# A change to a kernel

A Trainium2 kernel in raw Bass. Each change is traced through the code before it is run; then its result is given, and at the end why.

## The inputs

From the reference program:

~~~python
D_MODEL = 2048
BATCH = 1
SEQ = 256
DEPTH = 1
DEC_BATCH = 8
DEC_SEQ = 8
PAST_LEN = 256
PAGE_SIZE = 128
F32 = jnp.float32
N_META = 16
RMS_EPS = 1e-6
M_H = 4
M_DK = 128
M_DV = 256
M_CHUNK = 64
F_BIAS_INIT = 3.0
A_H = 8
A_DH = 128
IDX_H = 16
IDX_D = 64
TOPK_MAX = 256
Q_BLOCK = 128
REL_BUCKETS = 32
REL_MAX_DIST = 128
PEER_H = 8
PEER_DQ = 256
N_KEYS = 128
N_EXPERTS = N_KEYS * N_KEYS
PEER_TOPK = 16
PEER_BLOCK = 128
IN_SPLITS = (M_H * M_DK, M_H * M_DK, M_H * M_DV, M_H * M_DV, M_H, M_H,
             A_H * A_DH, A_H * A_DH, A_H * A_DH, IDX_H * IDX_D, IDX_D, IDX_H)
P_IN = sum(IN_SPLITS)
MIX = M_H * M_DV + A_H * A_DH
kernel_name = 'mlstm_dsa_peer_hybrid_step'
_drawn_inputs = setup_inputs
def setup_inputs(seed: int = 0) -> dict:
    key = jax.random.key(seed)
    ks = jax.random.split(key, 24)
    n_pages = PAST_LEN // PAGE_SIZE
    n_used = DEC_BATCH * n_pages
    n_pool = n_used + max(1, n_used // 4)
    def nrm(k, shape, s):
        return jax.random.normal(k, shape, F32) * s
    page_table = jax.random.permutation(ks[8], n_pool)[:n_used].reshape(DEC_BATCH, n_pages).astype(jnp.int32)
    return {
        'x_prompt': nrm(ks[0], (BATCH, SEQ, D_MODEL), 1.0),
        'x_sample': nrm(ks[1], (DEC_BATCH, DEC_SEQ, D_MODEL), 1.0),
        'cache_k': nrm(ks[2], (DEPTH, n_pool, PAGE_SIZE, A_H, A_DH), 1.0),
        'cache_v': nrm(ks[3], (DEPTH, n_pool, PAGE_SIZE, A_H, A_DH), 1.0),
        'cache_kidx': nrm(ks[4], (DEPTH, n_pool, PAGE_SIZE, IDX_D), 1.0),
        'state_C': nrm(ks[5], (DEPTH, DEC_BATCH, M_H, M_DK, M_DV), 0.1),
        'state_n': nrm(ks[6], (DEPTH, DEC_BATCH, M_H, M_DK), 0.1),
        'state_m': nrm(ks[7], (DEPTH, DEC_BATCH, M_H), 1.0),
        'page_table': page_table,
        'meta_tokens': nrm(ks[9], (N_META, D_MODEL), 1.0),
        'rel_bias': nrm(ks[10], (REL_BUCKETS, A_H), 0.5),
        'final_norm_g': 1.0 + nrm(ks[11], (D_MODEL,), 0.02),
        'norm1_g': 1.0 + nrm(ks[12], (DEPTH, D_MODEL), 0.02),
        'w_in': nrm(ks[13], (DEPTH, D_MODEL, P_IN), D_MODEL ** -0.5),
        'b_i': nrm(ks[14], (DEPTH, M_H), 0.1),
        'b_f': F_BIAS_INIT + nrm(ks[15], (DEPTH, M_H), 0.1),
        'mh_norm_g': 1.0 + nrm(ks[16], (DEPTH, M_H * M_DV), 0.02),
        'w_out': nrm(ks[17], (DEPTH, MIX, D_MODEL), MIX ** -0.5),
        'norm2_g': 1.0 + nrm(ks[18], (DEPTH, D_MODEL), 0.02),
        'peer_wq': nrm(ks[19], (DEPTH, D_MODEL, PEER_H * PEER_DQ), D_MODEL ** -0.5),
        'peer_k1': nrm(ks[20], (DEPTH, PEER_H, N_KEYS, PEER_DQ // 2), (PEER_DQ // 2) ** -0.5),
        'peer_k2': nrm(ks[21], (DEPTH, PEER_H, N_KEYS, PEER_DQ // 2), (PEER_DQ // 2) ** -0.5),
        'peer_u': nrm(ks[22], (DEPTH, N_EXPERTS, D_MODEL), D_MODEL ** -0.5),
        'peer_v': nrm(ks[23], (DEPTH, N_EXPERTS, D_MODEL), PEER_H ** -0.5),
    }
def setup_inputs(seed=0):
    import zlib
    import numpy as np
    out = dict(_drawn_inputs(seed))
    spreads = {}
    factors = {'final_norm_g': 8.423, 'b_f': 8.0, 'mh_norm_g': 3.107, 'norm2_g': 3.274}
    for name, (base, spread) in spreads.items():
        noise = np.random.default_rng([zlib.crc32(name.encode()), seed]).standard_normal(out[name].shape)
        drawn = base * np.exp(spread * noise) if base else spread * noise
        out[name] = __import__('jax').numpy.asarray(drawn.astype(out[name].dtype))
    for name, factor in factors.items():
        out[name] = (out[name] * factor).astype(out[name].dtype)
    return out
~~~

## The kernel

This version passes the check below. Parts that the changes do not touch are left out, as marked.

~~~python
from contextlib import ExitStack
import numpy as np
import concourse.bass as bass
from concourse import mybir
ALU = mybir.AluOpType
ACT = mybir.ActivationFunctionType
F32 = mybir.dt.float32
I32 = mybir.dt.int32
U32 = mybir.dt.uint32
FR = mybir.dt.float32r
AX_X = mybir.AxisListType.X
P = 128
D = 2048
KC = D // P
META, SEQ, SB, ST = 16, 256, 8, 8
TP = META + SEQ
TS = SB * ST
T = TP + TS
N = SEQ + TS
MH, DK, DV = 4, 128, 256
AH, DH = 8, 128
IH, ID = 16, 64
TOPK_P = 64
PAST, PAGE = 256, 128
TOPK_S = (PAST + ST) // 4
KS = PAST + ST
NK = 128
PH, PK = 8, 16
BUCKETS = 32
EPS = 1e-6
NEG = -1.0e30
GONE = -3.0e38
C_MQ, C_MK, C_MV, C_MO = 0, 512, 1024, 2048
C_IG, C_FG = 3072, 3076
C_AQ, C_AK, C_AV, C_IQ, C_IK, C_IW = 3080, 4104, 5128, 6152, 7176, 7240
J_MQ, J_MK, J_MV, J_MO, J_AQ, J_AK, J_AV, J_IQ = 0, 4, 8, 16, 24, 32, 40, 48
NJ = 56
NAT = [(0, 128), (128, 128), (256, 16), (TP, TS)]
XTILES = [(0, 128), (128, 128), (256, 80)]
NTILES = [(0, 128), (128, 128), (256, 64)]
BTW = 400
RW = 528
NG, ND, NW = 4, 4, 6
HD = 1024
HSTEPS = 6
POINTS_B = 2 * KC + 3 + 4 + 2 * KC + 1 + 8
LD = 256
SMALL_LOADS = 11
SM_W = (128, 80)
SM = 208
def bucket_of(rel):
    rel = np.maximum(rel, 0)
    half = BUCKETS // 2
    nf = np.maximum(rel, 1).astype(np.float32)
    scale = np.float32(np.log(128 / half))
    large = half + (np.log(nf / np.float32(half)).astype(np.float32) / scale * np.float32(BUCKETS - half)).astype(np.int32)
    return np.where(rel < half, rel, np.minimum(large, BUCKETS - 1))
def constants():
# ... lines 59 to 62 left out
    out["iota"] = np.tile(np.arange(P), (P, 1))
# ... lines 64 to 74 left out
    out["same_t"] = (p % ST)[:, None] == np.tile(np.arange(ST), SB)[None]
# ... lines 76 to 81 left out
    at, packed, col = {}, [], 0
    for name, a in out.items():
        at[name] = (col, a.shape)
# ... lines 85 to 87 left out
def plan_jobs():
    jobs = []
# ... lines 90 to 100 left out
        jobs += [("sR", h), ("sW", h), ("sS", h), ("sN", h), ("sT", h)]
        jobs += [("sC", h, b) for b in range(SB)]
    jobs += [("nout",)]
    jobs += [("bt", h) for h in range(AH)] + [("bs",)]
    for i in range(2):
        jobs += [("ix", i, h) for h in range(IH)]
        for h in range(AH + 1):
            jobs += [("aL", i, h)] if h < AH else []
            jobs += [("aP", i, h - 1), ("aO", i, h - 1)] if h else []
    jobs += [("wrep",)]
    jobs += [("sI", b) for b in range(SB)] + [("sScore",)]
    jobs = [(key, n % 8) for n, key in enumerate(jobs)]
    lane = 0
    for q in range(SB + 2):
        for key, at_ in (("sL", q), ("sP", q - 1)):
# ... lines 116 to 131 left out
def build(nc, a, o, consts, const_at):
    JOB, HOME, TURN = plan_jobs()
    ctx = ExitStack()
    base = 16512
    def at(name, offset, shape, dt=F32):
        return nc.alloc_sbuf_tensor_at(name, shape, dt, offset=base + offset, align_bytes=4)
    def sem(name):
        return ctx.enter_context(nc.semaphore(name))
    UV_DR = a["peer_uv"]
    ROUNDS = [PH * PK, PH * PK, PH * PK // 2]
    FIRST = [0, PH * PK, 2 * PH * PK]
    TOTAL = sum(ROUNDS)
    COLS = [P, P, TS]
    def tile_of(r):
        t = 0 if r < FIRST[1] else 1 if r < FIRST[2] else 2
        return t, r - FIRST[t]
    def rounds_by(point):
        return min(point, POINTS_B) * 3 // 2 + max(0, point - POINTS_B)
    def tail_sync(sp, out):
        def half_read(r):
            part, row = r // (2 * KC), r % (2 * KC)
            key = ("wo", "wq")[part % 2]
            k, f = (row // 2, row % 2) if part < 2 else (row % KC, row // KC)
            if k == KC - 1:
                take(sp, (key, 0 if part < 2 else 2, 2 * f + 1))
            else:
                sp.wait_ge(S["wk_used"], (2 * KC - 2) * part + row - (f if part >= 2 else 0) + 1)
        def weight_rows(w, part):
            for row in range(2 * KC):
                r = 2 * KC * part + row
                k, f = (row // 2, row % 2) if part < 2 else (row % KC, row // KC)
                if r >= NW:
                    half_read(r - NW)
                sp.dma_start(wk[r % NW][:], w[P * k:P * k + P, HD * f:HD * f + HD]).then_inc(wk_in[r % NW], 16)
        def broadcast(dst, src, done):
            sp.dma_start(dst[:], bass.AP(tensor=src.tensor, offset=src.offset, ap=[[0, P], [1, D]])).then_inc(S[done], 16)
        xp, xs = a["x_prompt"][0], a["x_sample"].rearrange("b t d -> (b t) d")
        yp, ys = o["y_prompt"][0], o["y_sample"].rearrange("b t d -> (b t) d")
        evacuated(sp, ("sT2",))
        for t in range(2):
            sp.dma_start(h1[t][:], xp[P * t:P * t + P]).then_inc(S["xr_in"], 16)
        for n in range(2):
            sp.dma_start(h1[2][TS * n:TS * n + TS, :], xs).then_inc(S["xr_in"], 16)
        broadcast(g2, a["norm2_g"][0], "g2_in")
        sp.dma_start(kT12[:], a["keys"].rearrange("d (n k) -> d n k", n=2 * PH)).then_inc(S["keys_in"], 16)
        weight_rows(a["w_out"][0], 0)
        weight_rows(a["peer_wq"][0], 1)
        broadcast(gf, a["final_norm_g"], "gf_in")
        weight_rows(a["w_out"][0], 2)
        weight_rows(a["peer_wq"][0], 3)
        for t in range(3):
            sp.wait_ge(S["y_done"], t + 1)
            out(yp[P * t:P * t + P] if t < 2 else ys, h1[t][0:COLS[t], :])
    def tail_tensor(pe, open_bank, close, flip):
        def add_rows(r):
            t, j = tile_of(r)
# ... lines 188 to 200 left out
            mm.then_inc(S["acc_done"], 1)
        def product(part, lhs, beside):
            key = ("wo", "wq")[part % 2]
            if part < 2:
                outs = [open_bank((key, 0, d)) for d in range(4)]
                for k in range(KC):
                    for d in range(4):
                        r = 2 * KC * part + 2 * k + d // 2
                        pe.wait_ge(wk_in[r % NW], 16 * (r // NW + 1))
                        mm = pe.matmul(outs[d][:], lhs[0][:, k, :], wk[r % NW][:, 512 * (d % 2):512 * (d % 2) + 512], start=(k == 0), stop=(k == KC - 1))
                        if k == KC - 1:
# ... lines 212 to 215 left out
            for f in range(2):
                outs = [[open_bank((key, t, 2 * f + d)) for d in range(2)] for t in (1, 2)]
                for k in range(KC):
                    r = 2 * KC * part + KC * f + k
                    pe.wait_ge(wk_in[r % NW], 16 * (r // NW + 1))
                    for n in range(2):
                        for d in range(2):
# ... lines 223 to 265 left out
        def beside():
            point[0] += 1
            while done[0] < rounds_by(point[0]) - 1:
                add_rows(done[0])
                done[0] += 1
# ... lines 271 to 274 left out
    def tail_scalar(act, link):
        def exp_gate(t, h):
            act.wait_ge(S["best_done"], PH * t + h + 1)
            nc.scalar.activation(gate[t][:, h, :], gate[t][:, h, :], ACT.Exp, accum_out=gsum[t][:, h:h + 1]).then_inc(S["gate_exp"], 1)
        def row_squares(t):
            w = COLS[t]
            act.wait_ge(S["acc_done"], FIRST[t] + ROUNDS[t])
            for d in range(4):
                ins = nc.scalar.activation(h1[t][0:w, 512 * d:512 * d + 512], accs[t][d][0:w, :], ACT.Square, accum_out=ssq[0:w, d:d + 1])
            ins.then_inc(S["sums_sq"], 1)
        def row_root(t):
            w = COLS[t]
            act.wait_ge(S["sums_ms"], t + 1)
            nc.scalar.activation(ssq[0:w, 0:1], ssq[0:w, 0:1], ACT.Sqrt).then_inc(S["sums_rms"], 1)
        def one_gelu(r):
            t, j = tile_of(r)
            act.wait_ge(S["dot_done"], r + 1)
            nc.scalar.activation(dots[t % 2][:, j:j + 1], dots[t % 2][:, j:j + 1], ACT.Gelu).then_inc(S["gelu_done"], 1)
            if t and j == 0:
                row_squares(t - 1)
            if t and j == 1:
                row_root(t - 1)
        def evacuate(key, dst):
            b = take(act, key)
            give(nc.scalar.copy(dst, b[:] if len(dst.shape) == 2 else b[:].rearrange("p (n w) -> p n w", n=4)), key)
        def project(g, beside):
            tiles = ((0,), (1, 2))[g]
            def squares_of(t, d):
                evacuated(act, ("wo", t, d))
                part = slice(512 * d, 512 * d + 512)
                return nc.scalar.activation(x2n[t][:, part], h1[t][:, part], ACT.Square, accum_out=nst[t][:, d:d + 1])
# ... lines 306 to 353 left out
        def beside():
            point[0] += 1
            while done[0] < min(rounds_by(point[0]), TOTAL):
                one_gelu(done[0])
                done[0] += 1
            if point[0] in gate_at:
                exp_gate(*gate_at[point[0]])
# ... lines 361 to 381 left out
        def top_pair(tops, places, src):
            link(nc.vector.max(tops[:, 0:8], src))
            link(nc.vector.max_index(places[:, 0:8], tops[:, 0:8], src))
        def next_pair(tops, places, src):
            link(nc.vector.match_replace(src, tops[:, 0:8], src, GONE))
            link(nc.vector.max(tops[:, 8:16], src))
            link(nc.vector.max_index(places[:, 8:16], tops[:, 8:16], src))
        def key_of(n):
            link(nc.vector.tensor_tensor(equal[:], rows3(placef[:, n, :]), cols3(iota[:, 0:PK]), ALU.is_equal))
            link(nc.vector.tensor_tensor(equal[:], equal[:], cols3(bestf[:, n, :]), ALU.mult))
            link(nc.vector.tensor_reduce(slot[:, n, :], equal[:], AX_X, ALU.add))
# ... lines 393 to 416 left out
        def halves():
            dve.wait_ge(S["e_done"], PH * 3)
            flat = gate[2][:].rearrange("p h k -> p (h k)")
            for n in range(2):
                half = slice(TS * n, TS * n + TS)
                link(nc.vector.tensor_copy(gate2[half, :], flat[half, half]))
                ins = nc.vector.tensor_copy(expert2[half, :], expert[2][half, half])
            ins.then_inc(S["c_rows"], 1)
        def diagonal(r):
            t, j = tile_of(r)
            weight = gate[t][:].rearrange("p h k -> p (h k)") if t < 2 else gate2[:]
            src = ident if t < 2 else ident2[:]
            dve.wait_ge(S["gelu_done"], r + 1)
            if r >= ND:
                dve.wait_ge(S["acc_done"], r - ND + 1)
            nc.vector.tensor_scalar(diag[r % ND][:, 0:COLS[t]], src, dots[t % 2][:, j:j + 1], weight[:, j:j + 1], ALU.mult, ALU.mult).then_inc(S["diag_done"], 1)
        def row_mean(t):
            w = COLS[t]
            dve.wait_ge(S["sums_sq"], t + 1)
            link(nc.vector.tensor_reduce(yst[0:w, 0:1], ssq[0:w, 0:4], AX_X, ALU.add))
            nc.vector.tensor_scalar(ssq[0:w, 0:1], yst[0:w, 0:1], 1.0 / D, EPS, ALU.mult, ALU.add).then_inc(S["sums_ms"], 1)
        def row_out(t):
            w = COLS[t]
            dve.wait_ge(S["sums_rms"], t + 1)
            link(nc.vector.reciprocal(yst[0:w, 1:2], ssq[0:w, 0:1]))
            dve.wait_ge(S["gf_in"], 16)
            for d in range(4):
                part = slice(512 * d, 512 * d + 512)
                ins = nc.vector.scalar_tensor_tensor(h1[t][0:w, part], accs[t][d][0:w, :], yst[0:w, 1:2], gf[0:w, part], ALU.mult, ALU.mult)
            ins.then_inc(S["y_done"], 1)
        def one_dot(r):
            t, j = tile_of(r)
            dve.wait_ge(row_in[r % NG], 16 * (r // NG + 1))
            u = rows_in[r % NG][:, 0:D]
            nc.vector.tensor_tensor_reduce(u, u, x2n[t][:], 1.0, 0.0, ALU.mult, ALU.add, dots[t % 2][:, j:j + 1]).then_inc(S["dot_done"], 1)
        def row_work(r):
            t, j = tile_of(r)
            if t and j == 1:
                row_mean(t - 1)
            if t and j == 2:
                row_out(t - 1)
        def project(g, beside):
            tiles = ((0,), (1, 2))[g]
            def add_input(t, d):
                part = slice(512 * d, 512 * d + 512)
                b = take(dve, ("wo", t, d))
                give(nc.vector.tensor_tensor(h1[t][:, part], h1[t][:, part], b[:], ALU.add), ("wo", t, d))
# ... lines 464 to 528 left out
    with ctx:
# ... lines 530 to 536 left out
        PR = 29696
        CH = T * 4
        projT = at("projT", PR, [P, NJ, T])
        xnat = at("xnat", PR, [P, 3, D])
        WR = PR + NJ * CH
# ... lines 542 to 545 left out
        mix = (mixA, mixB, mixC)
        NR = WR + 33024 + KC * CH
        mv_nat = at("mv_nat", NR, [P, 4, MH, DV + 1])
        av_nat = at("av_nat", NR + 16448, [P, 4, AH * DH])
# ... lines 550 to 558 left out
        CS = NR + 41024
        c1 = at("c1", CS, [P, const_at["bucket_hot"][0] - NC0])
        def const(name):
            c, shape = const_at[name]
            return c1[0:shape[0], c - NC0:c - NC0 + shape[1]]
# ... lines 564 to 582 left out
        st = at("st", cc + 400, [P, 8])
# ... lines 584 to 592 left out
        ML = PR + J_MV * CH
# ... lines 594 to 598 left out
        AV = PR + J_AV * CH
        qz = at("qz", AV, [P, SB * (TS + ST)])
        kwz = at("kwz", AV + 2304, [TS, SB, DK])
        MX = WR + 33024
# ... lines 603 to 606 left out
        bt = at("bt", WR, [P, AH, BTW])
        bt_raw = at("bt_raw", NR, [P, AH, BTW])
        bs_raw = at("bs_raw", NR + 12800, [AH * ST, KS])
        score = at("score", AV, [P, TP])
        keep = at("keep", AV + 1088, [P, TP])
        top8 = at("top8", AV + 2176, [P, 8])
        relu = [at(f"relu{s}", AV + 2208 + s * 1088, [P, TP]) for s in range(3)]
        logit = [at(f"logit{s}", AV + 5472 + s * 1088, [P, TP]) for s in range(2)]
        probT = [at(f"probT{s}", AV + 7648 + s * 1536, [P, 3, P]) for s in range(2)]
        SI = PR + 16384
        iqz = at("iqz", SI, [P, SB, P])
        kiT = at("kiT", SI + 4096, [P, SB, KS])
        reluS = at("reluS", NR + 8448, [P, SB, KS])
        wz = at("wz", SI + 12544, [P, SB * (TS + ST)])
        kT = [at(f"kT{s}", o_, [P, AH, KS]) for s, o_ in enumerate((NR, WR + 12800))]
        pz = at("pz", NR + 16896, [P, 3, AH, 2 * TS - ST])
        vpage = [at(f"vpage{s}", PR + s * 8192, [P, 2, AH * DH]) for s in range(2)]
        vnew = [at(f"vnew{s}", NR + 32832 + s * 4096, [ST, AH * DH]) for s in range(2)]
        qpad = at("qpad", AV, [P, SB, AH * (TS + ST)])
        SW = PR + J_AQ * CH
        scoreS = at("scoreS", SW, [TS, KS])
# ... lines 628 to 637 left out
        TK = 124928
# ... lines 639 to 666 left out
        bank = [ctx.enter_context(nc.psum_tensor(f"bank{i}", [P, 512], F32)) for i in range(8)]
        accs = [bank[4:8], bank[0:4], bank[4:8]]
        rb_dram = nc.dram_tensor("rb_dram", (AH, RW), F32).ap()
        bank_free = [sem(f"bank_free{i}") for i in range(8)]
        mm_ready = sem("mm_ready")
        S = {n: sem(n) for n in (
# ... lines 673 to 686 left out
        def take(eng, key):
            eng.wait_ge(mm_ready, JOB[key] + 1)
            return bank[HOME[key]]
        def give(ins, key):
            return ins.then_inc(bank_free[HOME[key]], 1)
        def evacuated(eng, key):
            eng.wait_ge(bank_free[HOME[key]], TURN[key] + 1)
        def banks_idle(eng, key, which=range(8)):
            for b in which:
                n = sum(1 for k in JOB if HOME[k] == b and JOB[k] <= JOB[key])
                if n > 0:
                    eng.wait_ge(bank_free[b], n)
# ... lines 699 to 703 left out
        scale_a = float(DH) ** -0.5
# ... lines 705 to 708 left out
        def _(sp):
            def out(dst, src):
                outs_sent[0] += 1
                sp.dma_start(dst, src).then_inc(S["out_sent"], 16)
            def load_weights(n):
                w, col, iters = w_parts[n]
                with sp.Fori(0, iters) as i:
                    for s in range(2):
                        sp.wait_ge(S["proj_mm"], (i + w_first[n]) * 4 + 2 * (s + 1))
                        src = w.rearrange("(k p) n -> p k n", p=P)[:, :, bass.ds(i * (2 * LD) + (col + LD * s), LD)]
                        sp.dma_start(wring[s][:], src).then_inc(S[f"w_in{s}"], 16)
            sp.dma_start(c0[:], consts[:, 0:NC0]).then_inc(S["const_in"], 16)
            xp, xs, mt = a["x_prompt"][0], a["x_sample"].rearrange("b t d -> (b t) d"), a["meta_tokens"]
            sp.dma_start(xnat[0:META, 0, :], mt).then_inc(S["x_in"], 16)
            sp.dma_start(xnat[META:P, 0, :], xp[0:P - META]).then_inc(S["x_in"], 16)
            sp.dma_start(xnat[:, 1, :], xp[P - META:2 * P - META]).then_inc(S["x_in"], 16)
            sp.dma_start(xnat[0:META, 2, :], xp[2 * P - META:SEQ]).then_inc(S["x_in"], 16)
            sp.dma_start(xnat[META:META + TS, 2, :], xs).then_inc(S["x_in"], 16)
            for r, g in ((0, a["norm1_g"][0]), (16, a["norm2_g"][0]), (32, a["final_norm_g"])):
                sp.dma_start(grow[r:r + KC, :], g.rearrange("(k p) -> k p", p=P)).then_inc(S["small_in"], 16)
# ... lines 729 to 731 left out
            sp.dma_start(bf[:], a["b_f"].rearrange("a h -> h a")).then_inc(S["small_in"], 16)
            sp.dma_start(m0[:], a["state_m"][0].rearrange("b h -> h b"), allow_slow_non_contiguous=True).then_inc(S["small_in"], 16)
            sp.dma_start(pages[:], a["page_table"].rearrange("b g -> (b g)").rearrange("(a n) -> a n", a=1)).then_inc(S["small_in"], 16)
            sp.dma_start(nrow[:], a["state_n"][0].rearrange("b h d -> (b h) d")).then_inc(S["small_in"], 16)
# ... lines 736 to 743 left out
            def rows_out(name, i, c=None):
                c0_, w_ = NAT[i]
                if i < 3:
                    dst = o[f"{name}_prompt"][0, 0]
                    dst = dst.rearrange("t h d -> t (h d)") if name != "kidx" else dst
                    dst = dst[c0_:c0_ + w_]
                else:
                    dst = o[f"{name}_sample"][0].rearrange("b t h d -> (b t) (h d)") if name != "kidx" \
                        else o[f"{name}_sample"][0].rearrange("b t d -> (b t) d")
                if c is not None:
                    dst = dst[:, c:c + 512]
                return dst
# ... lines 756 to 758 left out
            for i, (_, w_) in enumerate(NAT):
                evacuated(sp, ("nat", i, 3))
                evacuated(sp, ("nat", i, 2))
                sp.dma_start(rows_out("v", i), av_nat[0:w_, i, :]).then_inc(S["v_sent"], 16)
                for q in (4, 5):
                    evacuated(sp, ("nat", i, q))
# ... lines 765 to 770 left out
            def load_C(h):
                s = h % 2
                sp.dma_start(C0[s][:, :, 0:DV], a["state_C"][0][:, h].rearrange("b k v -> k b v")).then_inc(S[f"c_in{s}"], 16)
# ... lines 774 to 778 left out
            for h in range(MH):
# ... lines 780 to 782 left out
                if h + 2 < MH:
                    sp.wait_ge(S[f"c_sent{s}"], 16 * (h // 2 + 1))
                    sp.wait_ge(S["nsa_done"], h + 1)
                    load_C(h + 2)
            sp.dma_start(o["m_prompt"][0].rearrange("a h -> h a"), mrow[:, TP - 1:TP], allow_slow_non_contiguous=True).then_inc(S["m_sent"], 16)
            sp.dma_start(o["m_sample"][0].rearrange("b h -> h b"),
                         mrow[:, TP:T].rearrange("h (b t) -> h b t", t=ST)[:, :, ST - 1], allow_slow_non_contiguous=True).then_inc(S["m_sent"], 16)
            evacuated(sp, ("nout",))
            out(o["n_prompt"][0, 0], nrow[0:MH, :])
# ... lines 792 to 801 left out
            page = [sp.value_load(pages[0:1, n:n + 1], min_val=0, max_val=a["cache_v"].shape[1] - 1) for n in range(2 * SB)]
            def load_keys(b):
                for g in range(2):
                    sp.dma_start(kT[b % 2][:, :, P * g:P * g + P], a["keys_t"][page[2 * b + g]]).then_inc(S[f"k_in{b % 2}"], 16)
            def load_values(b):
                for g in range(2):
                    sp.dma_start(vpage[b % 2][:, g, :], a["cache_v"][0, page[2 * b + g]].rearrange("t h d -> t (h d)")).then_inc(S[f"v_in{b % 2}"], 16)
                sp.dma_start(vnew[b % 2][:], av_nat[ST * b:ST * b + ST, 3, :]).then_inc(S[f"v_in{b % 2}"], 16)
            for b in range(SB):
                for g in range(2):
                    sp.dma_start(kiT[:, b, P * g:P * g + P], a["kidx_t"][page[2 * b + g]]).then_inc(S["ki_in"], 16)
            sp.wait_ge(S["m_sent"], 32)
            evacuated(sp, ("bs",))
            load_keys(0)
            load_keys(1)
            evacuated(sp, ("aO", 1, AH - 1))
            load_values(0)
            load_values(1)
            for b in range(2, SB):
                take(sp, ("sL", b - 2))
                load_keys(b)
                sp.wait_ge(S["sO_done"], b - 1)
                load_values(b)
            tail_sync(sp, out)
            sp.wait_ge(S["out_sent"], 16 * outs_sent[0])
        @block.tensor
        def _(pe):
            def open_bank(key):
                if TURN[key]:
                    pe.wait_ge(bank_free[HOME[key]], TURN[key])
                return bank[HOME[key]]
            def close(mm):
                mm.then_inc(mm_ready, 1)
            def flip(out_, in_, rows):
                return pe.transpose(out_, in_, ident[0:rows, 0:rows])
            def norm_sum(key, turn, width, squares_):
                b = open_bank(key)
                for c in range(KC):
                    pe.wait_ge(S["square"], KC * turn + c + 1)
                    mm = pe.matmul(b[:, 0:width], ones, squares_[c % 2][:, 0:width], start=(c == 0), stop=(c == KC - 1))
                    if c < KC - 1:
                        mm.then_inc(S["square_used"], 1)
                close(mm)
            def weight_loop(n, rhs):
                first, iters, width = w_first[n], w_parts[n][2], T
                with pe.Fori(0, iters) as i:
                    for s in range(2):
                        for c in range(2):
                            dst_ = bank[2 * s + c][:, 0:width]
                            pe.wait_ge(S["w_lo"], i * 4 + (split_from[n] + 2 * s + c + 1))
                            pe.wait_ge(S["proj_lo" if s == 0 else "proj_hi"], (i + first) * 2 + (c + 1))
                            for k in range(KC):
                                pe.matmul(dst_, wh[n][c][:, k, :], rhs[0][:, k, :], start=(k == 0), stop=False)
# ... lines 855 to 857 left out
            def loop_read(n):
                done = 2 + 2 * (w_first[n] + w_parts[n][2])
                pe.wait_ge(S["proj_lo"], done)
                pe.wait_ge(S["proj_hi"], done)
# ... lines 862 to 973 left out
            for i in range(2):
                t0 = META + P * i
                for h in range(IH):
                    e = ID * (h % 2)
                    b = open_bank(("ix", i, h))
                    close(pe.matmul(b[:, 0:TP], projT[e:e + ID, J_IQ + h // 2, t0:t0 + P], ikT[e:e + ID, 0:TP], start=True, stop=True))
                for h in range(AH + 1):
                    if h < AH:
                        b = open_bank(("aL", i, h))
                        close(pe.matmul(b[:, 0:TP], projT[:, J_AQ + h, t0:t0 + P], projT[:, J_AK + h, 0:TP], start=True, stop=True))
                    if h >= 1:
                        k = i * AH + h - 1
                        b = open_bank(("aP", i, h - 1))
                        pe.wait_ge(S["prob_done"], k + 1)
                        for j in range(3):
                            c, w = NAT[j]
                            mm = flip(b[0:w, j * P:(j + 1) * P], logit[k % 2][:, c:c + w], P)
                        close(mm)
                        b = open_bank(("aO", i, h - 1))
                        evacuated(pe, ("aP", i, h - 1))
                        for j in range(3):
                            w = NAT[j][1]
                            mm = pe.matmul(b[:, 0:P], av_nat[0:w, j, DH * (h - 1):DH * h], probT[k % 2][0:w, j, :], start=(j == 0), stop=(j == 2))
                        close(mm)
            close(pe.matmul(open_bank(("wrep",))[:, 0:TS], const("spread_h"), iwT[:, TP:T], start=True, stop=True))
            pe.wait_ge(S["ki_in"], 16 * 2 * SB)
            pe.wait_ge(S["iqz_done"], 1)
            for q in range(SB):
                close(pe.matmul(open_bank(("sI", q))[:, 0:KS], iqz[:, q, :], kiT[:, q, :], start=True, stop=True))
# ... lines 1003 to 1053 left out
        def _(act):
            steps = [0]
            def link(ins):
                steps[0] += 1
                ins.then_inc(S["act_step"], 1)
                act.wait_ge(S["act_step"], steps[0])
            def square_all(turn, src, squares_, ready):
                for c in range(KC):
                    ready(c)
                    if c >= 2:
                        act.wait_ge(S["square_used"], (KC - 1) * turn + c - 1)
                    nc.scalar.activation(squares_[c % 2][:, 0:src.shape[2]], src[:, c, :], ACT.Square).then_inc(S["square"], 1)
            def root(key, turn, width):
                evacuated(act, key)
                nc.scalar.activation(rnorm[:, 0:width], rnorm[:, 0:width], ACT.Sqrt).then_inc(S["rnorm_sqrt"], 1)
            def loop_copy(n, dst):
                first, iters, width = w_first[n], w_parts[n][2], dst.shape[2]
                def high(i, c):
                    if c % 2 == 0:
                        act.wait_ge(S[f"w_in{c // 2}"], (i + (first + 1)) * 16)
                    act.wait_ge(S["proj_mm"], (i + first) * 4 + (c + 3))
                    nc.scalar.copy(wh[n][c % 2][:], wring[c // 2][:, :, P * (c % 2):P * (c % 2) + P]).then_inc(S["w_hi"], 1)
                with act.Fori(0, iters) as i:
                    high(i, 0)
# ... lines 1078 to 1088 left out
            def x_ready(c):
                if c % 4 == 0:
                    for i in range(3):
                        evacuated(act, ("x", i, c // 4))
            square_all(0, xT, squares, x_ready)
            root(("norm1",), 0, T)
            for k in range(KC):
                act.wait_ge(S["xn_done"], k + 1)
                nc.scalar.copy(xnh[:, k, :], xnT[:, k, :]).then_inc(S["xnh_done"], 1)
            loop_copy(0, projT[:, 0:J_AQ, :])
            loop_copy(1, projT[:, J_AQ:NJ, :])
            act.wait_ge(S["ws_in"], 16)
            for n in range(2):
                act.wait_ge(S["proj_mm"], 4 + 4 * 13 + 3 + n)
                nc.scalar.copy(wh[0][n][:, :, 0:SM_W[n]], wring[0][:, :, P * n:P * n + SM_W[n]]).then_inc(S["ws_hi"], 1)
            b = take(act, ("ik",))
            give(nc.scalar.copy(ikT[:], b[:, 0:T]), ("ik",))
# ... lines 1106 to 1111 left out
            link(nc.scalar.activation(tmp[:], tmp[:], ACT.Exp, scale=-1.0))
            nc.scalar.activation(tmp[:], tmp[:], ACT.Ln, bias=1.0).then_inc(S["gates_ln"], 1)
            b = take(act, ("natki",))
            for i, (_, w) in enumerate(NAT):
# ... lines 1116 to 1125 left out
            nc.scalar.activation(erow[:], mrow[:], ACT.Exp, scale=-1.0)
            nc.scalar.activation(wrow[:, TP:T], wrow[:, TP:T], ACT.Exp).then_inc(S["rows_exp"], 1)
            for h in range(MH):
                evacuated(act, ("mR", h))
                nc.scalar.activation(decay[:, 0:2, :], decay[:, 0:2, :], ACT.Exp)
                nc.scalar.activation(decay[0:META, 2, :], decay[0:META, 2, :], ACT.Exp).then_inc(S["decay_done"], 1)
                for i in range(2):
                    act.wait_ge(S["ssq"], 2 * h + i + 1)
                    nc.scalar.activation(st[:, 4 + i:5 + i], st[:, 4 + i:5 + i], ACT.Sqrt).then_inc(S["rms"], 1)
            for h in range(MH):
                evacuated(act, ("sR", h))
                nc.scalar.activation(decay[0:TS, 0, 0:TS], decay[0:TS, 0, 0:TS], ACT.Exp).then_inc(S["decay_done"], 1)
                act.wait_ge(S["ssq"], 2 * MH + h + 1)
                nc.scalar.activation(st[0:TS, 4:5], st[0:TS, 4:5], ACT.Sqrt).then_inc(S["rms"], 1)
            for i in range(2):
                for h in range(IH):
                    k = i * IH + h
                    if k >= 3:
                        act.wait_ge(S["relu_used"], k - 2)
                    b = take(act, ("ix", i, h))
                    if k == 0:
                        evacuated(act, ("nout",))
                    give(nc.scalar.activation(relu[k % 3][:], b[:, 0:TP], ACT.Relu), ("ix", i, h))
                for h in range(AH):
                    k = i * AH + h
                    act.wait_ge(S["logit_done"], k + 1)
                    nc.scalar.activation(logit[k % 2][:], logit[k % 2][:], ACT.Exp, bias=st[:, k % 2:k % 2 + 1],
                                         accum_out=st[:, 2 + k % 2:3 + k % 2]).then_inc(S["exp_done"], 1)
                    b = take(act, ("aP", i, h))
                    nc.scalar.copy(probT[k % 2][:, 0:2, :], b[:, 0:2 * P].rearrange("p (n w) -> p n w", n=2))
                    give(nc.scalar.copy(probT[k % 2][0:META, 2, :], b[0:META, 2 * P:3 * P]), ("aP", i, h))
                    b = take(act, ("aO", i, h))
                    give(nc.scalar.copy(mix[i][:, AH + h, :], b[:, 0:P]), ("aO", i, h))
            for q in range(SB):
                b = take(act, ("sI", q))
                give(nc.scalar.activation(reluS[:, q, :], b[:, 0:KS], ACT.Relu), ("sI", q))
            act.wait_ge(S["pz_zero"], 1)
            for q in range(SB + 1):
                if q < SB:
                    act.wait_ge(S["logitS_done"], q + 1)
                    nc.scalar.activation(logitS[q % 2][:], logitS[q % 2][:], ACT.Exp, bias=stS[:, q % 2:q % 2 + 1],
                                         accum_out=stS[:, 2 + q % 2:3 + q % 2]).then_inc(S["expS_done"], 1)
                if q:
                    n = q - 1
# ... lines 1170 to 1181 left out
        def _(pool):
# ... lines 1183 to 1191 left out
            for n in range(2):
# ... lines 1193 to 1197 left out
                pool.wait_ge(S["iqz_half"], n + 1)
            nc.gpsimd.tensor_copy(kiT[:, :, PAST:KS], ikT[:, TP:T].rearrange("p (b t) -> p b t", t=ST)).then_inc(S["iqz_done"], 1)
            pool.wait_ge(S["attn_done"], 1)
            nc.gpsimd.memset(pz[:], 0.0).then_inc(S["pz_zero"], 1)
# ... lines 1202 to 1206 left out
            for q in range(SB):
                if q >= 2:
                    take(pool, ("sL", q - 2))
                nc.gpsimd.tensor_copy(kT[q % 2][:, :, PAST:KS], projT[:, J_AK:J_AK + AH, TP + ST * q:TP + ST * q + ST]).then_inc(S["knew_done"], 1)
            tail_pool(pool)
        @block.vector
        def _(dve):
            steps = [0]
            def link(ins):
                steps[0] += 1
                ins.then_inc(S["vec_step"], 1)
                dve.wait_ge(S["vec_step"], steps[0])
            def mean(key, turn, width):
                b = take(dve, key)
                give(nc.vector.tensor_scalar(rnorm[:, 0:width], b[:, 0:width], 1.0 / D, EPS, ALU.mult, ALU.add), key)
                dve.wait_ge(S["rnorm_sqrt"], turn + 1)
                nc.vector.reciprocal(rnorm[:, 0:width], rnorm[:, 0:width]).then_inc(S["rnorm_done"], 1)
                dve.wait_ge(S["rnorm_done"], turn + 1)
            def loop_copy(n, dst):
                first, iters, width = w_first[n], w_parts[n][2], dst.shape[2]
                def low(i, c):
                    dve.wait_ge(S["w_hi"], i * 4 + (split_from[n] + c + 1))
                    part = slice(P * (c % 2), P * (c % 2) + P)
                    nc.vector.tensor_tensor(wl[c // 2][:, :, part], wring[c // 2][:, :, part], wh[n][c % 2][:].bitcast(F32), ALU.subtract)\
                        .then_inc(S["w_lo"], 1)
                def copy_last(i, c):
                    dve.wait_ge(S["proj_mm"], (i + (first - 1)) * 4 + (5 + c))
                    nc.vector.tensor_copy(dst[:, bass.ds(i * 4 + (c - 4), 1), :], bank[c][:, 0:width].rearrange("p (a t) -> p a t", a=1))\
                        .then_inc(S["proj_hi"], 1)
# ... lines 1236 to 1306 left out
                give(nc.vector.tensor_copy(brow[:, n * (RW // 2):(n + 1) * (RW // 2)], b[0:AH, 0:RW // 2]), ("bias", n))
            def head_output(b, rows_, i, e, turn, key, ht):
# ... lines 1309 to 1318 left out
                link(nc.vector.reciprocal(s0, s2))
                nc.vector.tensor_scalar(ht[0:rows_, :], ht[0:rows_, :], s0, None, ALU.mult).then_inc(S["hn"], 1)
            def mix_in(b, h, width, col, key):
                for c in range(2):
                    ins = nc.vector.scalar_tensor_tensor(mix[col // P][:, 2 * h + c, :], b[:, c * width:(c + 1) * width], gcol[:, 48 + 2 * h + c:49 + 2 * h + c],
                                                         projT[:, J_MO + 2 * h + c, META + col:META + col + width], ALU.mult, ALU.mult)
                give(ins, key)
# ... lines 1326 to 1394 left out
                give(nc.vector.tensor_copy(bt[:, h, :], b[:, 0:BTW]), ("bt", h))
            b = take(dve, ("bs",))
            give(nc.vector.tensor_copy(biasS[:], b[0:AH * ST, 0:KS]), ("bs",))
            for i in range(2):
# ... lines 1399 to 1411 left out
                    link(nc.vector.match_replace(score[:], top8[:], score[:], GONE))
                link(nc.vector.tensor_scalar(keep[:], score[:], -2.0e38, NEG, ALU.is_gt, ALU.mult))
                link(nc.vector.tensor_tensor(keep[:], keep[:], causal, ALU.add))
                for h in range(AH + 1):
                    if h < AH:
                        k = i * AH + h
                        if k >= 2:
                            take(dve, ("aP", (k - 2) // AH, (k - 2) % AH))
                        b = take(dve, ("aL", i, h))
                        give(nc.vector.scalar_tensor_tensor(logit[k % 2][:], b[:, 0:TP], scale_a, bt[:, h, P - P * i:P - P * i + TP], ALU.mult, ALU.add), ("aL", i, h))
                        evacuated(dve, ("aL", i, h))
                        link(nc.vector.tensor_tensor(logit[k % 2][:], logit[k % 2][:], keep[:], ALU.add))
                        nc.vector.tensor_reduce(st[:, k % 2:k % 2 + 1], logit[k % 2][:], AX_X, ALU.max, negate=True).then_inc(S["logit_done"], 1)
                    if h:
                        k = i * AH + h - 1
                        dve.wait_ge(S["exp_done"], k + 1)
                        link(nc.vector.reciprocal(st[:, 4 + k % 2:5 + k % 2], st[:, 2 + k % 2:3 + k % 2]))
                        nc.vector.tensor_scalar(logit[k % 2][:], logit[k % 2][:], st[:, 4 + k % 2:5 + k % 2], None, ALU.mult).then_inc(S["prob_done"], 1)
            dve.wait_ge(S["iqz_zero"], 1)
            b = take(dve, ("wrep",))
            give(nc.vector.tensor_tensor(n_block(wz), b[:, 0:TS].rearrange("p (b t) -> p b t", t=ST),
                                         const("same_t").rearrange("p (b t) -> p b t", t=ST), ALU.mult), ("wrep",))
            take(dve, ("aO", 1, AH - 1))
            evacuated(dve, ("wrep",))
# ... lines 1436 to 1449 left out
            link(nc.vector.tensor_scalar(keepS[:], scoreS[:], -2.0e38, NEG, ALU.is_gt, ALU.mult))
            nc.vector.tensor_tensor(keepS[:], keepS[:], const("causal_s"), ALU.add).then_inc(S["keepS_done"], 1)
            for q in range(SB + 1):
                if q < SB:
# ... lines 1454 to 1456 left out
                    give(nc.vector.scalar_tensor_tensor(logitS[q % 2][:], b[0:AH * ST, 0:KS], scale_a, biasS[:], ALU.mult, ALU.add), ("sL", q))
                    evacuated(dve, ("sL", q))
                    nc.vector.tensor_reduce(stS[:, q % 2:q % 2 + 1], logitS[q % 2][:], AX_X, ALU.max, negate=True).then_inc(S["logitS_done"], 1)
                if q:
                    n = q - 1
# ... lines 1462 to 1465 left out
INS = ["x_prompt", "x_sample", "cache_k", "cache_v", "cache_kidx", "state_C", "state_n", "state_m", "page_table",
       "meta_tokens", "rel_bias", "final_norm_g", "norm1_g", "w_in", "b_i", "b_f", "mh_norm_g", "w_out", "norm2_g",
       "peer_wq", "peer_k1", "peer_k2", "peer_u", "peer_v"]
OUTS = [("y_prompt", (1, SEQ, D)), ("y_sample", (SB, ST, D)),
# ... lines 1470 to 1473 left out
def kernel(**inputs):
# ... lines 1475 to 1478 left out
    for name in INS:
# ... lines 1480 to 1483 left out
        a[name] = nc.dram_tensor(f"in_{name}", arrays[f"in_{name}"].shape, dt, kind="ExternalInput").ap()
    for name, shape in OUTS:
        o[name] = nc.dram_tensor(f"out_{name}", shape, F32, kind="ExternalOutput").ap()
# ... lines 1487 to 1493 left out
    a["w_small"] = nc.dram_tensor("in_w_small", small.shape, F32, kind="ExternalInput").ap()
    arrays["in_peer_uv"] = np.concatenate([arrays.pop("in_peer_u")[0], arrays.pop("in_peer_v")[0]], 1)
    a["peer_uv"] = nc.dram_tensor("in_peer_uv", arrays["in_peer_uv"].shape, F32, kind="ExternalInput").ap()
# ... lines 1497 to 1499 left out
    for name in ("keys_t", "kidx_t"):
        a[name] = nc.dram_tensor(f"in_{name}", arrays[f"in_{name}"].shape, F32, kind="ExternalInput").ap()
    keys = np.stack([arrays.pop("in_peer_k1")[0], arrays.pop("in_peer_k2")[0]], 1)
    arrays["in_keys"] = np.ascontiguousarray(keys.transpose(3, 0, 1, 2).reshape(P, 2 * PH * NK))
    a["keys"] = nc.dram_tensor("in_keys", arrays["in_keys"].shape, F32, kind="ExternalInput").ap()
    const_at, packed = constants()
    arrays["in_constants"] = packed
    consts = nc.dram_tensor("in_constants", packed.shape, F32, kind="ExternalInput").ap()
# ... lines 1508 to 1511 left out
~~~

## The check

Each version is built for the chip and then run in the instruction-level simulator with its race detector on. The run must end, and the outputs must be finite and agree with the reference within bounds. A version can fail by a data race, a semaphore race, a deadlock, NaN or inf, wrong values, a read of memory that it has not written, or a refusal by the build. The simulator fills memory that was never written with NaN and refuses most reads of bytes that still belong to an earlier tile.

## Change 1, to the kernel above

~~~diff
--- before.py
+++ after.py
@@ -104,9 +104,10 @@
     jobs += [("bt", h) for h in range(AH)] + [("bs",)]
     for i in range(2):
         jobs += [("ix", i, h) for h in range(IH)]
-        for h in range(AH + 1):
+        for h in range(AH + 2):
             jobs += [("aL", i, h)] if h < AH else []
-            jobs += [("aP", i, h - 1), ("aO", i, h - 1)] if h else []
+            jobs += [("aP", i, h - 1)] if 1 <= h <= AH else []
+            jobs += [("aO", i, h - 2)] if h >= 2 else []
     jobs += [("wrep",)]
     jobs += [("sI", b) for b in range(SB)] + [("sScore",)]
     jobs = [(key, n % 8) for n, key in enumerate(jobs)]
@@ -156,8 +157,8 @@
                 take(sp, (key, 0 if part < 2 else 2, 2 * f + 1))
             else:
                 sp.wait_ge(S["wk_used"], (2 * KC - 2) * part + row - (f if part >= 2 else 0) + 1)
-        def weight_rows(w, part):
-            for row in range(2 * KC):
+        def weight_rows(w, part, rows_=range(2 * KC)):
+            for row in rows_:
                 r = 2 * KC * part + row
                 k, f = (row // 2, row % 2) if part < 2 else (row % KC, row // KC)
                 if r >= NW:
@@ -165,6 +166,8 @@
                 sp.dma_start(wk[r % NW][:], w[P * k:P * k + P, HD * f:HD * f + HD]).then_inc(wk_in[r % NW], 16)
         def broadcast(dst, src, done):
             sp.dma_start(dst[:], bass.AP(tensor=src.tensor, offset=src.offset, ap=[[0, P], [1, D]])).then_inc(S[done], 16)
+        sp.wait_ge(S["iqz_done"], 1)
+        weight_rows(a["w_out"][0], 0, range(NW))
         xp, xs = a["x_prompt"][0], a["x_sample"].rearrange("b t d -> (b t) d")
         yp, ys = o["y_prompt"][0], o["y_sample"].rearrange("b t d -> (b t) d")
         evacuated(sp, ("sT2",))
@@ -174,7 +177,7 @@
             sp.dma_start(h1[2][TS * n:TS * n + TS, :], xs).then_inc(S["xr_in"], 16)
         broadcast(g2, a["norm2_g"][0], "g2_in")
         sp.dma_start(kT12[:], a["keys"].rearrange("d (n k) -> d n k", n=2 * PH)).then_inc(S["keys_in"], 16)
-        weight_rows(a["w_out"][0], 0)
+        weight_rows(a["w_out"][0], 0, range(NW, 2 * KC))
         weight_rows(a["peer_wq"][0], 1)
         broadcast(gf, a["final_norm_g"], "gf_in")
         weight_rows(a["w_out"][0], 2)
@@ -611,14 +614,14 @@
         keep = at("keep", AV + 1088, [P, TP])
         top8 = at("top8", AV + 2176, [P, 8])
         relu = [at(f"relu{s}", AV + 2208 + s * 1088, [P, TP]) for s in range(3)]
-        logit = [at(f"logit{s}", AV + 5472 + s * 1088, [P, TP]) for s in range(2)]
+        logit = [at(f"logit{s}", o_, [P, TP]) for s, o_ in enumerate((AV + 5472, AV + 6560, ML))]
         probT = [at(f"probT{s}", AV + 7648 + s * 1536, [P, 3, P]) for s in range(2)]
         SI = PR + 16384
         iqz = at("iqz", SI, [P, SB, P])
         kiT = at("kiT", SI + 4096, [P, SB, KS])
         reluS = at("reluS", NR + 8448, [P, SB, KS])
         wz = at("wz", SI + 12544, [P, SB * (TS + ST)])
-        kT = [at(f"kT{s}", o_, [P, AH, KS]) for s, o_ in enumerate((NR, WR + 12800))]
+        kT = [at(f"kT{s}", o_, [P, AH, KS]) for s, o_ in enumerate((NR, 8192))]
         pz = at("pz", NR + 16896, [P, 3, AH, 2 * TS - ST])
         vpage = [at(f"vpage{s}", PR + s * 8192, [P, 2, AH * DH]) for s in range(2)]
         vnew = [at(f"vnew{s}", NR + 32832 + s * 4096, [ST, AH * DH]) for s in range(2)]
@@ -810,16 +813,18 @@
             for b in range(SB):
                 for g in range(2):
                     sp.dma_start(kiT[:, b, P * g:P * g + P], a["kidx_t"][page[2 * b + g]]).then_inc(S["ki_in"], 16)
-            sp.wait_ge(S["m_sent"], 32)
             evacuated(sp, ("bs",))
             load_keys(0)
             load_keys(1)
             evacuated(sp, ("aO", 1, AH - 1))
             load_values(0)
             load_values(1)
+            take(sp, ("sL", 0))
+            load_keys(2)
             for b in range(2, SB):
-                take(sp, ("sL", b - 2))
-                load_keys(b)
+                if b + 1 < SB:
+                    take(sp, ("sL", b - 1))
+                    load_keys(b + 1)
                 sp.wait_ge(S["sO_done"], b - 1)
                 load_values(b)
             tail_sync(sp, out)
@@ -977,23 +982,25 @@
                     e = ID * (h % 2)
                     b = open_bank(("ix", i, h))
                     close(pe.matmul(b[:, 0:TP], projT[e:e + ID, J_IQ + h // 2, t0:t0 + P], ikT[e:e + ID, 0:TP], start=True, stop=True))
-                for h in range(AH + 1):
+                for h in range(AH + 2):
                     if h < AH:
                         b = open_bank(("aL", i, h))
                         close(pe.matmul(b[:, 0:TP], projT[:, J_AQ + h, t0:t0 + P], projT[:, J_AK + h, 0:TP], start=True, stop=True))
-                    if h >= 1:
+                    if 1 <= h <= AH:
                         k = i * AH + h - 1
                         b = open_bank(("aP", i, h - 1))
                         pe.wait_ge(S["prob_done"], k + 1)
                         for j in range(3):
                             c, w = NAT[j]
-                            mm = flip(b[0:w, j * P:(j + 1) * P], logit[k % 2][:, c:c + w], P)
+                            mm = flip(b[0:w, j * P:(j + 1) * P], logit[k % 3][:, c:c + w], P)
                         close(mm)
-                        b = open_bank(("aO", i, h - 1))
-                        evacuated(pe, ("aP", i, h - 1))
+                    if h >= 2:
+                        k = i * AH + h - 2
+                        b = open_bank(("aO", i, h - 2))
+                        evacuated(pe, ("aP", i, h - 2))
                         for j in range(3):
                             w = NAT[j][1]
-                            mm = pe.matmul(b[:, 0:P], av_nat[0:w, j, DH * (h - 1):DH * h], probT[k % 2][0:w, j, :], start=(j == 0), stop=(j == 2))
+                            mm = pe.matmul(b[:, 0:P], av_nat[0:w, j, DH * (h - 2):DH * (h - 1)], probT[k % 2][0:w, j, :], start=(j == 0), stop=(j == 2))
                         close(mm)
             close(pe.matmul(open_bank(("wrep",))[:, 0:TS], const("spread_h"), iwT[:, TP:T], start=True, stop=True))
             pe.wait_ge(S["ki_in"], 16 * 2 * SB)
@@ -1146,16 +1153,20 @@
                     if k == 0:
                         evacuated(act, ("nout",))
                     give(nc.scalar.activation(relu[k % 3][:], b[:, 0:TP], ACT.Relu), ("ix", i, h))
-                for h in range(AH):
-                    k = i * AH + h
-                    act.wait_ge(S["logit_done"], k + 1)
-                    nc.scalar.activation(logit[k % 2][:], logit[k % 2][:], ACT.Exp, bias=st[:, k % 2:k % 2 + 1],
-                                         accum_out=st[:, 2 + k % 2:3 + k % 2]).then_inc(S["exp_done"], 1)
-                    b = take(act, ("aP", i, h))
-                    nc.scalar.copy(probT[k % 2][:, 0:2, :], b[:, 0:2 * P].rearrange("p (n w) -> p n w", n=2))
-                    give(nc.scalar.copy(probT[k % 2][0:META, 2, :], b[0:META, 2 * P:3 * P]), ("aP", i, h))
-                    b = take(act, ("aO", i, h))
-                    give(nc.scalar.copy(mix[i][:, AH + h, :], b[:, 0:P]), ("aO", i, h))
+                for h in range(AH + 2):
+                    if h < AH:
+                        k = i * AH + h
+                        act.wait_ge(S["logit_done"], k + 1)
+                        nc.scalar.activation(logit[k % 3][:], logit[k % 3][:], ACT.Exp, bias=st[:, k % 2:k % 2 + 1],
+                                             accum_out=st[:, 2 + k % 2:3 + k % 2]).then_inc(S["exp_done"], 1)
+                    if 1 <= h <= AH:
+                        k = i * AH + h - 1
+                        b = take(act, ("aP", i, h - 1))
+                        nc.scalar.copy(probT[k % 2][:, 0:2, :], b[:, 0:2 * P].rearrange("p (n w) -> p n w", n=2))
+                        give(nc.scalar.copy(probT[k % 2][0:META, 2, :], b[0:META, 2 * P:3 * P]), ("aP", i, h - 1))
+                    if h >= 2:
+                        b = take(act, ("aO", i, h - 2))
+                        give(nc.scalar.copy(mix[i][:, AH + h - 2, :], b[:, 0:P]), ("aO", i, h - 2))
             for q in range(SB):
                 b = take(act, ("sI", q))
                 give(nc.scalar.activation(reluS[:, q, :], b[:, 0:KS], ACT.Relu), ("sI", q))
@@ -1415,18 +1426,18 @@
                 for h in range(AH + 1):
                     if h < AH:
                         k = i * AH + h
-                        if k >= 2:
-                            take(dve, ("aP", (k - 2) // AH, (k - 2) % AH))
+                        if k >= 3:
+                            take(dve, ("aP", (k - 3) // AH, (k - 3) % AH))
                         b = take(dve, ("aL", i, h))
-                        give(nc.vector.scalar_tensor_tensor(logit[k % 2][:], b[:, 0:TP], scale_a, bt[:, h, P - P * i:P - P * i + TP], ALU.mult, ALU.add), ("aL", i, h))
+                        give(nc.vector.scalar_tensor_tensor(logit[k % 3][:], b[:, 0:TP], scale_a, bt[:, h, P - P * i:P - P * i + TP], ALU.mult, ALU.add), ("aL", i, h))
                         evacuated(dve, ("aL", i, h))
-                        link(nc.vector.tensor_tensor(logit[k % 2][:], logit[k % 2][:], keep[:], ALU.add))
-                        nc.vector.tensor_reduce(st[:, k % 2:k % 2 + 1], logit[k % 2][:], AX_X, ALU.max, negate=True).then_inc(S["logit_done"], 1)
+                        link(nc.vector.tensor_tensor(logit[k % 3][:], logit[k % 3][:], keep[:], ALU.add))
+                        nc.vector.tensor_reduce(st[:, k % 2:k % 2 + 1], logit[k % 3][:], AX_X, ALU.max, negate=True).then_inc(S["logit_done"], 1)
                     if h:
                         k = i * AH + h - 1
                         dve.wait_ge(S["exp_done"], k + 1)
                         link(nc.vector.reciprocal(st[:, 4 + k % 2:5 + k % 2], st[:, 2 + k % 2:3 + k % 2]))
-                        nc.vector.tensor_scalar(logit[k % 2][:], logit[k % 2][:], st[:, 4 + k % 2:5 + k % 2], None, ALU.mult).then_inc(S["prob_done"], 1)
+                        nc.vector.tensor_scalar(logit[k % 3][:], logit[k % 3][:], st[:, 4 + k % 2:5 + k % 2], None, ALU.mult).then_inc(S["prob_done"], 1)
             dve.wait_ge(S["iqz_zero"], 1)
             b = take(dve, ("wrep",))
             give(nc.vector.tensor_tensor(n_block(wz), b[:, 0:TS].rearrange("p (b t) -> p b t", t=ST),
~~~

### Trace

1. Hunks in diff order.
 - `plan_jobs`: per-head job order becomes aL(h), aP(h-1), aO(h-2), over `AH + 2` trips.
 - `weight_rows`: gains a row range. `tail_sync` waits `iqz_done` and sends rows 0..5 of part 0 into `wk[0..5]` ahead of `evacuated(sp, ("sT2",))`; rows 6..31 stay in the old place.
 - `logit`: third slot at `ML`. `kT[1]` moves from `WR + 12800` to 8192.
 - sp: the `m_sent` wait goes, and `load_keys` runs one batch ahead.
 - pe, act, dve: attention loops follow the new order, with `logit[k % 3]` and `k >= 3`.

2. Does PE order equal job order? `mm_ready` is one counter and `take` waits `JOB[key] + 1`, so they must match. PE trips: h=0 aL0; h=1 aL1, aP0; h=2 aL2, aP1, aO0; h=8 aP7, aO6; h=9 aO7. The job list gives the same, 24 jobs per i as before, so later bank numbers do not shift. Equal.

3. Can the bank ring of eight block? In the steady part aL(h) is job 3h. Eight jobs back lies aP(h-4). For aP(h-1) it is aO(h-5), and for aO(h-2) it is aL(h-2). All are evacuated by trips that do not depend on the newly opened bank. ACT trip 2 does exp2, aP1, aO0; PE has issued aL2, aP1, aO0 by then, with aO0 needing only `evacuated(pe, ("aP", i, 0))`, done in ACT trip 1. DVE trip 3 takes aP0, which PE issued in trip 1 after `prob_done` 1 from DVE trip 1. No cycle.

4. Is a `logit` slot overwritten early? k=3 writes slot 0 after `take(dve, ("aP", 0, 0))`, whose matmul has read slot 0. k=8 (i=1, h=0) writes slot 2 after aP(0,5); 5 % 3 = 2. k=15 writes slot 0 after k=12. PE, ACT and DVE all use `% 3`. Closed by the `k >= 3` take.

5. `st` still has two slots. Maximum k+2 overwrites the bias that exp k reads: DVE waited `exp_done` k+1 in trip k+1 before that. ACT exp k+2 rewrites `st[2 + k % 2]` after `logit_done` k+3, which DVE sends after the linked reciprocal of k. Reciprocal k+2 rewrites `st[4 + k % 2]`, which `tensor_scalar` k reads without a link. It waits `exp_done` k+3; ACT issues exp k+2 only after taking aP(k) in its trip k+1, and PE ran aP(k) only after `prob_done` k+1. For the last pair, k=5 and 7, the same chain holds, although the DVE take then covers only aP(4). Closed.

6. `probT` has two slots. ACT writes slot k in trip k+1, and in trip k it took aO(k-2), the previous reader. PE reads it in aO(k) after `evacuated(pe, ("aP", i, h - 2))`. `DH * (h - 2):DH * (h - 1)` and `AH + h - 2` both name the same head. Good.

7. `ML` = 29696 + 8·1344 = 40448, so the new slot is 40448..41536. `vpage[1]` covers 37888..46080. `load_values(1)` follows `evacuated(sp, ("aO", 1, AH - 1))`, by which all transposes of logits are done. `iqz` starts at 46080, clear. The older tenants of `ML` besides `projT` and `xnat` are in lines left out; the first write at k=2 follows `take(dve, ("aL", 0, 2))`, after all earlier PE work, and two `exp_done` waits, which cover ACT. A DMA out of those bytes would not be covered, but none is printed.

8. `load_keys` ahead: sL0 → keys 2, then b=2: sL1 → keys 3, b=6: sL5 → keys 7, b=7 none. Keys b+1 share a slot with b-1, whose matmul `take` has shown finished. `k_in` per slot still has one batch in flight: sL(b-1) had waited for its own keys. Values up to b-1 are already requested when sp waits sL(b-1). Pool's new columns wait `take(pool, ("sL", q - 2))` as before, on columns 256..263, which the DMAs do not write.

9. Is `kT[1]` at 8192 free? 8·264·4 = 8448 bytes, 8192..16640. `PR` - 21504 (16·1344) = 8192, which would fit a T-wide rounded x, but the names there are in lines left out. Anything read by PE before `bs` is ordered by `evacuated(sp, ("bs",))`. Inside bounds and below 29696.

10. What did the `m_sent` wait guard? `mrow` leaves by two DMAs. The Trainium skill states that two DMAs through one engine are not ordered, so a queue position gives nothing; the completion semaphore does. `bt_raw` already covers `NR`..`NR + 12800`, which includes `kT[0]`, so the plausible object is old `kT[1]`, 117760..126208, now vacated. Whether a later tail tensor overwrites `mrow`, and where `mrow` lies, is in lines left out. No other printed line waits `m_sent`. This stays open.

11. The six early rows: sp reaches them after `sO_done` 6 and the last `load_values(7)`. PE may still be in sP and sO. `wk` is declared in lines left out. `TK` = 124928 lay inside old `kT[1]`, and `MX` = 137984; moving `kT[1]` removes that overlap, which fits the earlier load. `r >= NW` is false for rows 0..5, so no reuse wait is skipped, and `wk_in` counts stay in row order. Printed lines show no overlap with `qpad`, `pz`, `vpage` or `kT`, nor prove its absence.

12. Weighing: the head pipeline, semaphore counts and key prefetch all close. The open places are the `mrow` bytes without `m_sent` and the `wk` bytes before `sT2`; either would be a data race. The riskiest new access that closes is the third logit slot, closed by the aP(k-3) take. The forecast is a pass, with a race as the alternative.

Verdict before the run: it passes the check (chance of passing: 62 in 100).

### Result

The version failed with a semaphore race.

~~~text
SemaphoreRace: The program ends on core 0 but no engine of the core is ordered after these semaphore increments. Wait for each on core 0 before the program ends (a plain Pool drain also waits for Pool's own DMAs):
  semaphore $112 m_sent: SP (I-350) (incremented it to 16), SP (I-351) (incremented it to 32)
~~~

## Trying a fix

The message names two increments of `m_sent` by SP: I-350 takes it to 16 and I-351 to 32. They match the stores of `mrow` to `m_prompt` and `m_sample`, each with `.then_inc(S["m_sent"], 16)`. The change deleted `sp.wait_ge(S["m_sent"], 32)`, the only printed wait on that semaphore, and the final wait counts only `out_sent`. No engine is therefore ordered after either store when the program ends. Step 10 saw that no other printed line waits, but looked only at reuse of the `mrow` bytes. A repair needs a wait for the full 32 on core 0. A wait at the end would satisfy the message; the old place, before the key loads, also keeps the later loads and the tail from overwriting `mrow` early, wherever it lies.

~~~diff
--- before.py
+++ after.py
@@ -814,4 +814,5 @@
                 for g in range(2):
                     sp.dma_start(kiT[:, b, P * g:P * g + P], a["kidx_t"][page[2 * b + g]]).then_inc(S["ki_in"], 16)
+            sp.wait_ge(S["m_sent"], 32)
             evacuated(sp, ("bs",))
             load_keys(0)
~~~

Two stores add 16 each, so a wait for 32 covers both before SP goes on and ends. Both are issued earlier by SP and wait for nothing later, so no deadlock is added, and no count or address changes. The third logit slot, the moved `kT[1]` and the early key loads stay. The remaining risk is a second fault that the first one hid, most likely in the unprinted `wk` bytes; no data race in the message speaks for a pass. Chance of passing: 90 in 100.

The patched version passed the check.

The run confirms that the restored wait for 32 covers both `mrow` stores and that no second fault shows in the simulator; the patched version was not run on a chip. The patch cures the fault and takes back one line of the change, so `load_keys(0)` again waits for the stores. A wait beside the closing `out_sent` wait would also order both increments; whether `mrow` needs the earlier place rests on left-out lines.

## Why change 1 failed

The deciding rule comes from the message: some engine must be ordered after every increment of a DMA completion semaphore before the program ends. Before the change, SP met it in the middle of its stream, by the wait for the full count that it passed on its way to the end.

Harm on a chip is unclear. The Trainium skill's page on DMA says that data is known to have landed once the full count has arrived, so without the wait the kernel does not wait for its two outputs by that route. The same page says that a later DMA's increment on an SDMA engine lands after that engine's earlier writes, and the later `y` stores, with 128 and 64 rows, likely use all 16 engines. Whether later code overwrites `mrow` is not printed.

The trace in hindsight. Step 10 went wrong. It recorded "No other printed line waits `m_sent`" and then asked only which bytes the wait guarded, assuming that its purpose was reuse of `mrow` or of old `kT[1]`. Its guess about `kT[1]` came by elimination from `bt_raw`; the address of `mrow`, which would settle it, is not printed. Its words "a queue position gives nothing" go too far: within one queue of one DMA engine, a later write comes after an earlier read. Nothing is ordered across the engines over which the packets may be spread, so queue position alone still does not protect all of `mrow`. Listing the two `then_inc(S["m_sent"], 16)` lines beside the closing `sp.wait_ge(S["out_sent"], 16 * outs_sent[0])` would have shown the increments left without any wait. Step 12 said that the semaphore counts close, which was false for `m_sent`, reduced the matter to `mrow` and `wk` bytes and named a data race as the only alternative.

Step 3 calls aL(h) job 3h; counted from aL0 as zero, the steady index is 3h - 3. The eight-back results still hold. Step 7 counts two `exp_done` waits before the first write of the third logit slot at k=2. Only one comes before it, in DVE trip 1, because the wait of trip 2 stands after that write; the one wait still follows ACT's earlier work.

The early `wk` rows left open in steps 11 and 12 stand unchanged in the patched version, and so do the moved `kT[1]` and the early key loads. The patched version passed the check with them in place.

To carry over. When a change deletes a wait on a DMA completion semaphore, list every increment of that semaphore and find another wait that covers the full count before the program ends, or, for DMAs that Pool itself issued, a plain Pool drain. Do this apart from asking which buffer the wait protected.
